# A change to a kernel

A Trainium2 kernel in raw Bass. Each change is traced through the code before it is run; then its result is given, and at the end why.

## The inputs

From the reference program:

~~~python
D_MODEL = 1024
BATCH = 1
SEQ = 256
DEPTH = 2
N_META = 16
D_RNN = D_MODEL
LRU_HEADS = 16
LRU_HEAD_DIM = D_RNN // LRU_HEADS
CONV_A = 4
LRU_C = 8.0
D_CONV = D_MODEL
CONV_B = 3
N_GROUPS = 4
EXPERTS_PER_GROUP = 8
N_EXPERTS = N_GROUPS * EXPERTS_PER_GROUP
TOP_K = 2
D_EXPERT = D_MODEL // 2
BLK = 128
N_MIXERS = 2
N_A_LAYERS = (DEPTH + 1) // 2
N_B_LAYERS = DEPTH // 2
ALPHA = (2.0 * DEPTH) ** 0.25
BETA = (8.0 * DEPTH) ** -0.25
LN_EPS = 1e-5
SSM_GROUP = 16
N_GROUPS_2 = D_MODEL // SSM_GROUP
SSM_STATE = 64
DT_MIN = 1e-3
DT_MAX = 1e-1
N_HEADS = 8
QK_NOPE = 128
QK_ROPE = 64
V_HEAD = 128
Q_LORA = 384
KV_LORA = 256
ROPE_THETA = 10000.0
Q_BLOCK = 128
SM_SCALE = (QK_NOPE + QK_ROPE) ** -0.5
NEG_INF = -1e30
D_FF = 4 * D_MODEL
N_A_LAYERS_2 = DEPTH // 2
N_B_LAYERS_2 = DEPTH - N_A_LAYERS_2
DN_ALPHA = (2 * DEPTH) ** 0.25
DN_BETA = (8 * DEPTH) ** -0.25
RMS_EPS = 1e-6
_drawn_inputs = setup_inputs
def setup_inputs(seed=0):
    out = dict(first_inputs(seed))
    for name, value in second_inputs(seed + 1).items():
        if name != "x":
            out[name + "_2"] = value
    return out
def setup_inputs(seed=0):
    import zlib
    import numpy as np
    out = dict(_drawn_inputs(seed))
    spreads = {}
    factors = {'lru_conv_b': 3.752,
     'lru_b_a': 8.0,
     'lru_b_i': 8.0,
     'moe_b_group': 8.0,
     'moe_b_expert': 7.02,
     'ssm_lam_re_2': 64.0,
     'ssm_lam_im_2': 45.768,
     'ssm_log_dt_2': 46.848,
     'ssm_b_re_2': 63.936,
     'ssm_b_im_2': 64.0,
     'ssm_c_re_2': 64.0,
     'ssm_c_im_2': 64.0,
     'kv_norm_g_2': 8.0,
     'q_norm_g_2': 8.0}
    for name, (base, spread) in spreads.items():
        noise = np.random.default_rng([zlib.crc32(name.encode()), seed]).standard_normal(out[name].shape)
        drawn = base * np.exp(spread * noise) if base else spread * noise
        out[name] = __import__('jax').numpy.asarray(drawn.astype(out[name].dtype))
    for name, factor in factors.items():
        out[name] = (out[name] * factor).astype(out[name].dtype)
    return out
~~~

## The kernel

This version passes the check below. Parts that the changes do not touch are left out, as marked.

~~~python
from contextlib import ExitStack
import math
import numpy as np
import concourse.bass as bass
from concourse import mybir
F32 = mybir.dt.float32
I32 = mybir.dt.int32
U32 = mybir.dt.uint32
ALU = mybir.AluOpType
ACT = mybir.ActivationFunctionType
AX = mybir.AxisListType
P = 128
D = 1024
DC = D // P
NMETA = 16
SEQ = 256
T = NMETA + SEQ
# ... lines 18 to 21 left out
NG, EPG = 4, 8
NE = NG * EPG
# ... lines 24 to 38 left out
HEADS, NOPE, ROPE, VH = 8, 128, 64, 128
QL, KVL = 384, 256
SM_SCALE = (NOPE + ROPE) ** -0.5
DFF = 4 * D
# ... lines 43 to 49 left out
def first_and_second_block(nc, a, out):
    rot_dram = nc.dram_tensor("s5_rotations", [4, P, SLOT], F32).ap()
    ctx = ExitStack()
    with ctx:
# ... lines 54 to 96 left out
        def S(name):
            name = shared.get(name, name)
            if name not in sems:
                sems[name] = nc.alloc_semaphore(name)
            return sems[name]
        def nth(name, count):
            return S(name), base.get(name, 0) + count
# ... lines 104 to 108 left out
        rowb = sb("rowb", [P, D])
        multi = sb("multi", [P, 3072])
        ident = sb("ident", [P, P])
        ones = sb("ones", [P, P])
        before = sb("before", [P, P])
        par = sb("par", [P, DC, 14])
        w_route = sb("w_route", [P, 2, DC, NG + NE])
        b_route = sb("b_route", [1, 2, NG + NE])
        iota_e = sb("iota_e", [P, P])
        slot_ids = sb("slot_ids", [P, NE + 1])
# ... lines 119 to 122 left out
        eps_t = sb("eps_t", [P, 3])
# ... lines 124 to 132 left out
        ps = ctx.enter_context(nc.psum_tensor("ps", [P, 8, 512], F32))
# ... lines 134 to 138 left out
        meta_d = rowb[:, P:2 * P].rearrange("p (c t) -> p c t", c=DC)
        meta_acc = rowb[:, 2 * P:2 * P + 64].rearrange("p (a t) -> p a t", a=4)
        flat = tmp_a[0:4, T:2 * T]
        one_hot = rowb[:, 0:3 * P].rearrange("p (b s) -> p b s", b=3)
# ... lines 143 to 148 stand in the diff
        def cols(w, c0, n):
            return w[:, c0:c0 + n].rearrange("(k p) n -> p k n", p=P)
# ... lines 151 to 153 left out
        def add(name, source, over):
            plan.append((name, source, over))
# ... lines 156 to 165 left out
        for hf in range(2):
# ... lines 167 to 173 left out
        for hf in range(2):
# ... lines 175 to 177 left out
        def add_mlp(layer):
            for j in range(8):
                add(f"ff1_{layer}_{j}", cols(a["w_ff1_2"][layer], 512 * j, 512), (f"ff_proj{layer}", 4 * j + 4))
            add_rows(f"ff2_{layer}_", a["w_ff2_2"][layer], 8, f"mlp{layer}", 2)
        add_mlp(0)
        add("kv_a", cols(a["kv_w_a_2"], 0, KVL + ROPE), ("latent", 3))
# ... lines 184 to 190 stand in the diff
        turns = [0] * NSLOT
        holder = [None] * NSLOT
# ... lines 193 to 213 left out
        for name, _, over in plan:
# ... lines 215 to 224 left out
        def slot_wait(eng, name):
            eng.wait_ge(loaded[place[name]], 16 * (turn[name] + 1))
        def slot_view(name, k, n):
            return ring[:, place[name], 0:k * n].rearrange("p (k n) -> p k n", k=k)
        def region(start, *shape):
# ... lines 230 to 234 left out
                return v.rearrange("p (a b) -> p a b", a=shape[0])
            if len(shape) == 3:
                return v.rearrange("p (a b c) -> p a b c", a=shape[0], b=shape[1])
            return v
        PAD_A = CONV_A - 1
        w_gates = region(0, 2, DC, LHD)
        lru_x = region(1024, DC, T + PAD_A)
        lru_c = region(3224, DC, T)
        lru_y = region(5400, DC, T)
        lru_r = region(7576, DC, T)
        lru_i = region(9752, DC, T)
# ... lines 246 to 251 left out
        sc_z = region(1300, DC, SEQ)
# ... lines 253 to 265 left out
        s5_y = region(0, DC, SEQ)
# ... lines 267 to 277 left out
        ff = region(0, DFF // P, SEQ)
        qnT = region(0, HEADS, SEQ)
        knT = region(2048, HEADS, SEQ)
        val = region(4096, 2, HEADS * VH)
        qrT = region(6144, HEADS // 2, SEQ)
        krT = region(7168, SEQ)
        oT = region(7424, HEADS, SEQ)
        ckv = region(9472, 2, KVL + ROPE)
        cq = region(10112, 2, QL)
        ckvT = region(10880, KVL // P, SEQ)
        cqT = region(11392, QL // P, SEQ)
# ... lines 289 to 296 left out
        sq_sum = region(14592, 64)
        rope_u = region(14656, 512)
# ... lines 299 to 301 left out
        g_kv = region(15200, KVL)
        g_q = region(15456, QL)
        qr_rot_b = [qr_rot, qr_in]
        kr2 = region(15840, 2, 2, ROPE)
# ... lines 306 to 319 left out
        def _(sp):
# ... lines 321 to 417 left out
        def _(pool):
            step = [0]
            def link(ins):
                step[0] += 1
                ins.then_inc(S("pool_step"), 1)
                pool.wait_ge(*nth("pool_step", step[0]))
# ... lines 424 to 512 left out
        def _(pe):
# ... lines 514 to 527 left out
            def project(name, c, bank, t0, n, sem_):
                w = slot_view(name, DC, 512)
                for k in range(DC):
                    mm = pe.matmul(ps[:, bank, 0:n], w[:, k, P * c:P * c + P], hT[:, k, t0:t0 + n],
                                   start=(k == 0), stop=(k == DC - 1))
                mm.then_inc(S(sem_), 1)
            def project_part(name, c, bank, at, t0, n):
                w = slot_view(name, DC, 512)
                for k in range(DC):
# ... lines 537 to 543 stand in the diff
                    t0 = BLOCKS[b][0] - t_off
# ... lines 545 to 550 stand in the diff
                    return mm
                for p_ in range(last - 1):
                    slot_wait(pe, pieces[p_])
                    for b in blocks:
                        mm = piece(p_, b)
                    mm.then_inc(S(f"{n}_piece"), 1)
                for b in blocks:
                    slot_wait(pe, pieces[last - 1])
# ... lines 559 to 564 stand in the diff
                for k in range(DC):
                    for q in range(4):
                        mm = pe.matmul(ps[32 * q:32 * q + 32, bank, 0:256].rearrange("p (u n) -> p u n", u=2),
# ... lines 568 to 597 left out
            def s5_constants(k):
# ... lines 599 to 610 left out
                if k >= 8:
                    pe.wait_ge(*nth("s5_cm", 4 * (k - 8) + 4))
                    pe.wait_ge(*nth("prep_out", k - 5))
# ... lines 614 to 619 stand in the diff
                def logits(i):
                    b = blocks[i]
                    t0, m = BLOCKS[b]
                    out_ = ps[0:m, 7, 36 * i:36 * i + 36]
                    for k in range(DC):
                        pe.matmul(out_, hT[:, k, t0:t0 + m], w_route[:, l, k, :], start=(k == 0 and b == 1), stop=False,
                                  skip_group_check=True)
                    return pe.matmul(out_, ones[0:1, 0:m], b_route[0:1, l, :], start=False, stop=(i == nb - 1),
                                     skip_group_check=True)
                if l == 0:
# ... lines 630 to 635 stand in the diff
                        logits(i - 1)
                        if l == 0:
# ... lines 638 to 643 stand in the diff
                    mm = pe.matmul(ps[:, 6, 32 * d_:32 * nb], (before if d_ == 0 else ones)[:, :], o[:, 0:32 * (nb - d_)],
                                   start=(d_ == 0), stop=(d_ == nb - 1), skip_group_check=True)
                mm.then_inc(S(f"ranks{l}"), 1)
                for j in range(nb):
# ... lines 648 to 653 stand in the diff
                pe.wait_ge(*nth(f"choices_ready{l}", 1))
                for i, b in enumerate(blocks):
                    m = BLOCKS[b][1]
                    at = BLOCKS[b][0] - (0 if l == 0 else NMETA)
# ... lines 658 to 717 left out
                with pe.If(rounds > 1):
                    pe.wait_ge(*nth(f"y_ready{l}", NE))
                    with pe.Fori(1, rounds) as r:
                        with pe.Fori(0, NE) as e:
                            n = (r - 1) * NE + e
                            pe.wait_ge(*nth(f"more_slots{l}", n + 1))
                            dispatch(blocks, 0, DC, 6, CAP).then_inc(S(f"more_dispatched{l}"), 1)
# ... lines 725 to 728 left out
                            pe.transpose(ps[:, 4, 256:256 + P], hid[0], ident[:, :]).then_inc(S(f"more_hid_turned{l}"), 1)
                            pe.wait_ge(*nth(f"more_hidT{l}", n + 1))
                            down(hidT[0], 4, ring[:, 2, :]).then_inc(S(f"more_used{l}"), 1)
# ... lines 732 to 737 stand in the diff
            for c in range(DC):
                mm = pe.transpose(ps[:, 7, 14 * c:14 * c + 14], rowb[0:14, P * c:P * c + P], ident[0:14, 0:14])
            mm.then_inc(S("par_turned"), 1)
            pe.wait_ge(*nth("x_hT", 6))
            def lru_gates(m):
                pe.wait_ge(*nth("lru_conv", m + 1))
                if m >= 2:
                    pe.wait_ge(*nth("lru_sig", m - 1))
# ... lines 746 to 751 left out
            for j in range(16):
                if j >= 4:
                    pe.wait_ge(*nth("lru_evac", j - 3))
                name = ("lru_x0", "lru_x1", "lru_y0", "lru_y1")[j // 4]
                if j % 4 == 0:
                    slot_wait(pe, name)
                project(name, j % 4, 2 + j % 4, 0, T, "lru_proj")
                if j == 1:
                    pe.wait_ge(*nth("gates_loaded", 64))
                    pe.wait_ge(*nth("par_ready", 1))
                if 2 <= j < 10:
# ... lines 763 to 770 stand in the diff
                pe.matmul(ps[:, 4 if name == "meta_sum" else 5, 0:NMETA], ones[:, :], meta_acc[:, 0 if name == "meta_sum" else 1, :],
                          start=True, stop=True).then_inc(S("meta_summed" if name == "meta_sum" else "meta_squared"), 1)
            t_first = NMETA - (CONV_B - 1)
            def sc_first(i):
# ... lines 775 to 778 left out
                for c, kind in enumerate(("cg", "v", "bg")):
                    slot_wait(pe, f"sc_{kind}0")
# ... lines 781 to 790 left out
            for m in range(1, DC):
                for i, kind in enumerate(("cg", "v", "bg")):
                    name = f"sc_{kind}{m // 4}"
                    if m % 4 == 0:
                        slot_wait(pe, name)
                    if m >= 2:
                        pe.wait_ge(*nth("sc_z", m - 1))
# ... lines 798 to 805 stand in the diff
            pe.wait_ge(*nth("maps_ready", 1))
# ... lines 807 to 819 left out
            def s5_out(s0):
# ... lines 821 to 823 left out
                if s0 % 4 == 0 and m >= 2:
                    pe.wait_ge(*nth("s5_y", m - 1))
                if s0 == 0:
                    pe.wait_ge(*nth("s5_ncre", 1))
                for term in range(4):
                    for s in (s0, s0 + 1):
                        c = slice(32 * (s % 4), 32 * (s % 4) + 32)
                        q1, q2 = s5_q1[s % 4], s5_q2[s % 4]
                        left, right = ((mp[:, 2, m, c], q1[:, 0, :]), (s5_ncre[:, m, c], q2[:, 1, :]),
                                       (mp[:, 3, m, c], q1[:, 1, :]), (mp[:, 3, m, c], q2[:, 0, :]))[term]
                        mm = pe.matmul(ps[c, 4 + m % 2, 0:SEQ], left, right, start=(term == 0), stop=(term == 3),
                                       skip_group_check=True)
# ... lines 836 to 843 left out
            for m in range(DC):
                for i, kind in enumerate("vg"):
                    name = f"glu_{kind}{m // 4}"
                    if m % 4 == 0:
                        slot_wait(pe, name)
                    if m >= 2:
                        pe.wait_ge(*nth("glu_done", m - 1))
                    w = slot_view(name, DC, 512)
                    for k in range(DC):
# ... lines 853 to 860 stand in the diff
                    transposes(before_, [1, 2], f"{before_}_normed", only=i)
                    slot_wait(pe, name)
                    pe.wait_ge(*nth(f"{before_}_hT", 2 * i + 2))
                    for c in range(4):
                        mm = project_part(name, c, 2 + c, P * i, NMETA + P * i, P)
                        if i == 1:
                            mm.then_inc(S(f"ff_proj{layer}"), 1)
            def mlp(layer, before_):
                ff_first(layer, before_)
                for c in range(4, DFF // P):
                    name = f"ff1_{layer}_{c // 4}"
                    if c % 4 == 0:
                        slot_wait(pe, name)
# ... lines 874 to 881 stand in the diff
                pe.wait_ge(*nth("mlp0_hT", 2 * b + 2))
                for name, n, bank in (("kv_a", KVL + ROPE, 2), ("q_a", QL, 4)):
                    slot_wait(pe, name)
                    w = slot_view(name, DC, n)
# ... lines 886 to 889 left out
            pe.wait_ge(*nth("kv_normed", 2))
            for k in range(KVL // P):
# ... lines 892 to 904 stand in the diff
            for h in range(HEADS):
                for k in range(2):
                    mm = pe.matmul(ps[:, 2 + h // 2, SEQ * (h % 2):SEQ * (h % 2) + SEQ], wkv[:, k, h, 0:NOPE], ckvT[:, k, :],
# ... lines 908 to 913 stand in the diff
                    bank = (7, 0, 1, 6)[2 * b + hh]
                    for k in range(2):
# ... lines 916 to 925 stand in the diff
                for k in range(3):
                    mm = pe.matmul(ps[:, 2 + h // 2, SEQ * (h % 2):SEQ * (h % 2) + SEQ], w[:, k, h % 4, 0:NOPE], cqT[:, k, :],
# ... lines 928 to 955 stand in the diff
                if u >= 4:
                    pe.wait_ge(*nth("score_max", u - 3))
                n = P * (b + 1)
                r = slice(64 * (h % 2), 64 * (h % 2) + 64)
# ... lines 960 to 970 left out
            def weigh(u):
                h, b = u // 2, u % 2
                pe.wait_ge(*nth("probT", u + 1))
                if h >= 2 and b == 0:
                    pe.wait_ge(*nth("oT", h - 1))
# ... lines 976 to 980 left out
            for u in range(2 * HEADS + 4):
                if u < 2 * HEADS:
                    scores(u)
                if 3 <= u < 2 * HEADS + 3:
# ... lines 985 to 992 stand in the diff
            A = nc.scalar.activation
            step = [0]
            def link(ins):
                step[0] += 1
                ins.then_inc(S("act_step"), 1)
                act.wait_ge(*nth("act_step", step[0]))
            def evac_turned(n, blocks, bank=0, only=None):
                for i, b in enumerate(blocks):
# ... lines 1001 to 1003 left out
                    for h in range(2):
                        j = 2 * i + h
                        act.wait_ge(*nth(f"{n}_turned", j + 1))
                        A(hT[:, 4 * h:4 * h + 4, t0:t0 + m], ps[:, bank + j % 2, :].rearrange("p (c n) -> p c n", c=4)[:, :, 0:m],
                          ACT.Copy).then_inc(S(f"{n}_hT"), 1)
            def deviations(n, only=None):
                for i, b in enumerate(ln_blocks[n]):
# ... lines 1011 to 1014 left out
                    A(mean_var[0:m, i, 2:3], mean_var[0:m, i, 1:2], ACT.Sqrt, bias=eps_t[0:m, 0:1]).then_inc(S(f"{n}_sd"), 1)
            def s5_constants(k):
                if k == 2:
# ... lines 1018 to 1022 left out
                    A(pre[0:SG, 8, :], pre[0:SG, 7, :], ACT.Sin, scale=0.5).then_inc(S("p_sin"), 1)
# ... lines 1024 to 1026 left out
                    A(pre[0:SG, 10, :], pre[0:SG, 10, :], ACT.Sin, scale=-1.0, bias=eps_t[0:SG, 1:2]).then_inc(S("p_sin"), 1)
            def moe(l):
# ... lines 1029 to 1034 stand in the diff
                rt = tmp_a[:, :]
                A(rt[:, 16:16 + 4 * nb], rt[:, 0:4 * nb], ACT.Exp).then_inc(S(f"gexp{l}"), 1)
# ... lines 1037 to 1043 left out
                A(flat[:, 0:nt], ps[0:4, 4, 0:nt], ACT.Copy).then_inc(S(f"choices_flat{l}"), 1)
                act.wait_ge(*nth(f"choices_spread{l}", 1))
                A(spread[:, :, 0:nt], ps[:, 0:4, 0:nt], ACT.Copy).then_inc(S(f"spread_out{l}"), 1)
                for e in range(NE):
# ... lines 1048 to 1051 left out
                    A(hidT[b], ps[:, 4 + b, 256:256 + P], ACT.Copy).then_inc(S(f"hidT_ready{l}"), 1)
# ... lines 1053 to 1057 left out
                    if l == 0 and e == 0:
                        act.wait_ge(*nth("meta_turned", 1))
                        A(meta_h[:, :, :], ps[:, 6, 0:DC * NMETA].rearrange("p (c t) -> p c t", c=DC), ACT.Copy).then_inc(S("meta_out"), 1)
# ... lines 1061 to 1063 left out
                with act.If(rounds > 1):
                    with act.Fori(1, rounds) as r:
                        with act.Fori(0, NE) as e:
# ... lines 1067 to 1073 left out
                            A(hidT[0], ps[:, 4, 256:256 + P], ACT.Copy).then_inc(S(f"more_hidT{l}"), 1)
                act.end_ifs()
                deviations(f"ffn{l}", only=0)
                if l == 0:
                    act.wait_ge(*nth("meta_squared", 1))
                    A(meta_acc[:, 2, :], ps[:, 5, 0:NMETA], ACT.Sqrt, scale=1.0 / D, bias=eps_t[:, 0:1]).then_inc(S("meta_sd"), 1)
# ... lines 1080 to 1084 left out
            A(soft[:, 1, :], soft[:, 0, :], ACT.Exp, scale=-1.0).then_inc(S("lam_exp"), 1)
            def lru_gate_act(m):
                act.wait_ge(*nth("lru_gated", m + 1))
                A(lru_r[:, m, :], ps[:, m % 2, 0:T], ACT.Sigmoid, bias=par[:, m, 5:6]).then_inc(S("act_r"), 1)
                A(lru_i[:, m, :], ps[:, 6 + m % 2, 0:T], ACT.Sigmoid, bias=par[:, m, 6:7]).then_inc(S("lru_sig"), 1)
                act.wait_ge(*nth("act_r", m + 1))
                A(lru_r[:, m, :], lru_r[:, m, :], ACT.Tanh, scale=soft[:, 4, m:m + 1]).then_inc(S("lru_tanh"), 1)
            for j in range(DC):
                act.wait_ge(*nth("lru_proj", j + 1))
                A(lru_x[:, j, PAD_A:PAD_A + T], ps[:, 2 + j % 4, 0:T], ACT.Copy).then_inc(S("lru_evac"), 1)
                if j == 2:
                    act.wait_ge(*nth("soft", 1))
                if j >= 2:
# ... lines 1098 to 1113 stand in the diff
                act.wait_ge(*nth("rot_turns", g + 1))
                A(rot[b][:, :, 0, :], rot[b][:, :, 1, :], ACT.Abs).then_inc(S("rot_abs"), 1)
                act.wait_ge(*nth("rot_abs", g + 1))
                A(rot[b][:, :, 0, :], rot[b][:, :, 0, :], ACT.Sin, scale=-2 * PI_IN, bias=eps_t[:, 1:2]).then_inc(S("rot_ready"), 1)
                A(rot[b][:, :, 1, :], rot[b][:, :, 1, :], ACT.Sin, scale=2 * PI_IN).then_inc(S("rot_ready"), 1)
            for m in range(DC):
# ... lines 1120 to 1122 left out
                A(sc_cg[m % 2], ps[:, SC_BANKS[m % 2][0], 0:TC], ACT.Copy).then_inc(S("sc_cg_out"), 1)
# ... lines 1124 to 1129 left out
            A(s5_ncre, maps[:, 2], ACT.Copy, scale=-1.0).then_inc(S("s5_ncre"), 1)
            for m in range(DC):
                act.wait_ge(*nth("s5_y", m + 1))
                A(s5_g[:, m, :], s5_y[:, m, :], ACT.Gelu_apprx_tanh).then_inc(S("s5_g"), 1)
            for m in range(DC):
                act.wait_ge(*nth("glu_proj", m + 1))
                if m >= 2:
                    act.wait_ge(*nth("glu_done", m - 1))
                A(s5_sig[m % 2], ps[:, 2 * (m % 2) + 1, 0:SEQ], ACT.Sigmoid).then_inc(S("glu_sig"), 1)
            def mlp(layer, before_):
                for i in range(2):
                    deviations(before_, only=i)
                    evac_turned(before_, [1, 2], only=i)
                for c in range(DFF // P):
                    act.wait_ge(*nth(f"ff_proj{layer}", c + 1))
                    A(ff[:, c, :], ps[:, 2 + c % 4, 0:SEQ], ACT.Relu).then_inc(S(f"ff_relu{layer}"), 1)
            mlp(0, "s5")
            for i in range(2):
                deviations("mlp0", only=i)
                evac_turned("mlp0", [1, 2], only=i)
            act.wait_ge(*nth("angles", 1))
# ... lines 1151 to 1153 left out
            A(cos_t, angk, ACT.Sin, scale=-1.0, bias=eps_t[:, 1:2]).then_inc(S("a_tab"), 1)
            for b in range(2):
# ... lines 1156 to 1186 stand in the diff
                if u < 2 * HEADS:
                    n = P * (u % 2 + 1)
                    act.wait_ge(*nth("score_max", u + 1))
                    A(prob[u % 4][:, 0:n], prob[u % 4][:, 0:n], ACT.Exp, bias=sq_sum[:, 16 + u:17 + u], scale=1.0,
                      accum_out=sq_sum[:, 32 + u:33 + u]).then_inc(S("prob_exp"), 1)
                if u >= 3:
                    v = u - 3
                    act.wait_ge(*nth("prob_turned", v + 1))
                    A(probT[v % 2][:, 0:v % 2 + 1, :], ps[:, 4 + v % 2, 0:P * (v % 2 + 1)].rearrange("p (c n) -> p c n", n=P),
                      ACT.Copy).then_inc(S("probT"), 1)
# ... lines 1197 to 1199 left out
        def _(dve):
            V = nc.vector
            step = [0]
            def link(ins):
                step[0] += 1
                ins.then_inc(S("dve_step"), 1)
                dve.wait_ge(*nth("dve_step", step[0]))
# ... lines 1207 to 1212 left out
            def normalised(n, i, b, write):
# ... lines 1214 to 1222 left out
                src, dst, bias = write(x, hres[0:m, b, :], bias_bc[0:m, :])
# ... lines 1224 to 1229 left out
            def mix_norm(n, write=plain):
                blocks = ln_blocks[n]
# ... lines 1232 to 1452 left out
            def moe(l):
                blocks = moe_blocks[l]
# ... lines 1455 to 1572 left out
            def lru_decay(m):
# ... lines 1574 to 1577 left out
                link(V.reciprocal(q, q))
            def lru_scan(m):
                q, t = lru_x[:, m, 0:T], lru_q[:, m, :]
                link(V.tensor_tensor(t, t, q, ALU.mult))
# ... lines 1582 to 1588 stand in the diff
                link(V.tensor_scalar(lru_c[:, m, :], lru_x[:, m, 0:T], par[:, m, 0:1], par[:, m, 4:5], ALU.mult, ALU.add))
                for k in range(1, CONV_A):
                    ins = V.scalar_tensor_tensor(out=lru_c[:, m, :], in0=lru_x[:, m, k:k + T], scalar=par[:, m, k:k + 1],
# ... lines 1592 to 1595 left out
                dve.wait_ge(*nth("lru_conv", m + 1))
                if m >= 3:
# ... lines 1598 to 1606 stand in the diff
                if g == 0:
                    dve.wait_ge(*nth("iota_t", 1))
# ... lines 1609 to 1635 left out
                V.tensor_tensor(sc_z[:, m, :], sc_a, ps[:, SC_BANKS[b][2], 0:SEQ], ALU.mult).then_inc(S("sc_z"), 1)
# ... lines 1637 to 1678 left out
                V.tensor_tensor(s5_y[:, m, :], s5_sig[m % 2], ps[:, 2 * (m % 2), 0:SEQ], ALU.mult).then_inc(S("glu_done"), 1)
            mix_norm("s5")
            def mlp(layer):
                for c in range(DFF // P):
                    dve.wait_ge(*nth(f"ff_relu{layer}", c + 1))
                    V.tensor_tensor(ff[:, c, :], ff[:, c, :], ff[:, c, :], ALU.mult).then_inc(S(f"ff_sq{layer}"), 1)
# ... lines 1685 to 1696 left out
            def rotate(x, dst, nh, b):
# ... lines 1698 to 1702 left out
                link(V.tensor_tensor(u[1], x[:, :, h:ROPE], s, ALU.mult))
                link(V.tensor_tensor(dst[:, :, 0:h], u[0], u[1], ALU.subtract))
# ... lines 1705 to 1721 stand in the diff
                V.tensor_copy(val[:, b, 512 * hh:512 * hh + 512], ps[:, (7, 0, 1, 6)[j], :]).then_inc(S("values_out"), 1)
            for b in range(2):
                dve.wait_ge(*nth("q_rope", b + 1))
                src = ps[:, (7, 0)[b], :].rearrange("p (h n) -> p h n", h=HEADS)
                rotate(src, qr_rot_b[b], HEADS, b).then_inc(S("q_rotated"), 1)
                dve.wait_ge(*nth("q_rotated", b + 1))
            dve.wait_ge(*nth("attn_left", 1))
            def mask_and_max(u):
# ... lines 1730 to 1740 left out
                V.tensor_reduce(sq_sum[:, 16 + u:17 + u], x[:, 0:n], AX.X, ALU.max, negate=True).then_inc(S("score_max"), 1)
# ... lines 1742 to 1757 left out
                    V.tensor_copy(oT[:, h, :], ps[:, 6 + h % 2, 0:SEQ]).then_inc(S("oT"), 1)
# ... lines 1759 to 1778 left out
~~~

## The check

Each version is built for the chip and then run in the instruction-level simulator with its race detector on. The run must end, and the outputs must be finite and agree with the reference within bounds. A version can fail by a data race, a semaphore race, a deadlock, NaN or inf, wrong values, a read of memory that it has not written, or a refusal by the build. The simulator fills memory that was never written with NaN and refuses most reads of bytes that still belong to an earlier tile.

## Change 1, to the kernel above

~~~diff
--- before.py
+++ after.py
@@ -143,6 +143,7 @@
         meta_w = [rowb[:, 384 + 64 * b:448 + 64 * b].rearrange("p (q t) -> p q t", q=4) for b in range(2)]
         silu = [rowb[:, 512 + 128 * b:640 + 128 * b] for b in range(2)]
         hid = [rowb[:, 768 + 128 * b:896 + 128 * b] for b in range(2)]
+        quad_sum, meta_quads = rowb[:, 0:NMETA], multi[:, 2048:3072]
         y_out = [multi[:, 2048 + 256 * b:2304 + 256 * b] for b in range(2)]
         hidT = [multi[:, 2560 + 128 * b:2688 + 128 * b] for b in range(2)]
         loaded = [S(f"slot{s}_loaded") for s in range(NSLOT)]
@@ -184,7 +185,7 @@
         add("q_a", cols(a["q_w_a_2"][0], 0, QL), ("latent", 4))
         add("kv_b", rows(a["kv_w_b_2"], 0, KVL), ("values", 4))
         for j in range(2):
-            add(f"q_b{j}", cols(a["q_w_b_2"][0], 768 * j, 768), ("q_rope", 2))
+            add(f"q_b{j}", cols(a["q_w_b_2"][0], 768 * j, 768), ("queries", 2 * j + 2))
         add_rows("attn_out", a["attn_w_o_2"][0], 2, "mla", 2)
         add_mlp(1)
         place, turn, at = {}, {}, 0
@@ -537,7 +538,7 @@
                     mm = pe.matmul(ps[:, bank, at:at + n], w[:, k, P * c:P * c + P], hT[:, k, t0:t0 + n],
                                    start=(k == 0), stop=(k == DC - 1))
                 return mm
-            def rows_out(n, blocks, pieces, left, t_off):
+            def rows_out(n, blocks, pieces, left, t_off, ready, between=None):
                 last = len(pieces) - 1
                 def piece(p_, b):
                     m = BLOCKS[b][1]
@@ -545,6 +546,8 @@
                     w = slot_view(pieces[p_], 4, D)
                     for k in range(4):
                         kk = 4 * p_ + k
+                        if b == blocks[0]:
+                            pe.wait_ge(*nth(ready, kk + 1))
                         for hf in range(2):
                             mm = pe.matmul(ps[0:m, 2 + 2 * b + hf, :], left[:, kk, t0:t0 + m],
                                            w[:, k, 512 * hf:512 * hf + 512], start=(kk == 0), stop=(kk == 4 * last + 3))
@@ -559,6 +562,8 @@
                     mm = piece(last - 1, b)
                     if b == blocks[-1]:
                         mm.then_inc(S(f"{n}_piece"), 1)
+                    if between and b == blocks[0]:
+                        between()
                     slot_wait(pe, pieces[last])
                     piece(last, b).then_inc(S(f"{n}_mixed"), 1)
             def gate_up(x, bank, gu):
@@ -614,6 +619,9 @@
                     for n in range(4):
                         mm = pe.transpose(ps[:, 6, P * n:P * n + P], s5_cm[n], ident[:, :])
                     mm.then_inc(S("s5_cm_turned"), 1)
+            def keep_busy(n):
+                for _ in range(n):
+                    pe.matmul(ps[:, 5, 0:288], before[:, :], w_route[:, 1, :, :].rearrange("p k n -> p (k n)"), start=True, stop=True)
             def moe(l):
                 blocks = moe_blocks[l]
                 nb = len(blocks)
@@ -630,6 +638,8 @@
                     pe.wait_ge(*nth("route_loaded", 16 * 8))
                     pe.wait_ge(*nth("consts", 6))
                 for i in range(nb):
+                    if blocks[i] == 2:
+                        keep_busy(3)
                     transposes(f"mix{l}", blocks, f"mix{l}_normed", only=i)
                     if blocks[i] == 2:
                         pe.wait_ge(*nth(f"mix{l}_hT", 2 * i))
@@ -638,6 +648,7 @@
                             logits(0)
                 pe.wait_ge(*nth(f"mix{l}_hT", 2 * nb))
                 logits(nb - 1).then_inc(S(f"logits{l}"), 1)
+                keep_busy(10)
                 pe.wait_ge(*nth(f"choice{l}", 1))
                 o = rowb[:, 800:800 + 32 * nb]
                 for d_ in range(nb):
@@ -648,6 +659,7 @@
                     mm = pe.matmul(ps[:, 7, P:P + 32], ones[:, :], o[:, 32 * j:32 * j + 32], start=(j == 0), stop=(j == nb - 1),
                                    skip_group_check=True)
                 mm.then_inc(S(f"totals{l}"), 1)
+                keep_busy(10)
                 pe.wait_ge(*nth(f"slots_of_tokens{l}", 1))
                 for h in range(2):
                     dispatch(blocks, 4 * h, 4, 6 - h, P).then_inc(S(f"dispatched{l}"), 1)
@@ -732,6 +744,7 @@
                             pe.wait_ge(*nth(f"more_y{l}", n + 1))
                             combine(l, weights_t[0], y_out[0], meta_w[0], False).then_inc(S(f"more_combined{l}"), 1)
                 pe.end_ifs()
+                keep_busy(10)
             pe.wait_ge(*nth("ident", 1))
             transposes("x", [0, 1, 2], None)
             pe.wait_ge(*nth("vectors_loaded", 16 * 9))
@@ -763,8 +776,23 @@
                     lru_gates(j - 2)
             pe.wait_ge(*nth("lru_evac", 16))
             pe.wait_ge(*nth("lru_sig", DC))
-            pe.wait_ge(*nth("lru_z", DC))
-            rows_out("mix0", [0, 1, 2], ["lru_out0", "lru_out1"], lru_y, 0)
+            for j in range(2):
+                slot_wait(pe, f"lru_out{j}")
+                w = slot_view(f"lru_out{j}", 4, D)
+                for hf in range(2):
+                    for q in range(4):
+                        if hf == 0:
+                            pe.wait_ge(*nth("lru_z", 4 * j + q + 1))
+                        mm = pe.matmul(ps[32 * q:32 * q + 32, 2 + hf, :], lru_y[:, 4 * j + q, 0:32], w[:, q, 512 * hf:512 * hf + 512],
+                                       start=(j == 0), stop=(j == 1), skip_group_check=True)
+            mm.then_inc(S("meta_quads"), 1)
+            def meta_rows_out():
+                pe.wait_ge(*nth("quads_out", 2))
+                pe.wait_ge(*nth("quad_sum", 1))
+                for hf in range(2):
+                    mm = pe.matmul(ps[0:NMETA, 2 + hf, :], quad_sum, meta_quads[:, 512 * hf:512 * hf + 512], start=True, stop=True)
+                mm.then_inc(S("mix0_mixed"), 1)
+            rows_out("mix0", [1, 2], ["lru_out0", "lru_out1"], lru_y, 0, "lru_z", meta_rows_out)
             moe(0)
             for name in ("meta_sum", "meta_square"):
                 pe.wait_ge(*nth(name, 1))
@@ -798,8 +826,7 @@
                     bank = SC_BANKS[m % 2][i]
                     t0, n = (t_first, TC) if kind != "bg" else (NMETA, SEQ)
                     project(name, m % 4, bank, t0, n, f"sc_{kind}")
-            pe.wait_ge(*nth("sc_z", DC))
-            rows_out("mix1", [1, 2], ["sc_out0", "sc_out1"], sc_z, NMETA)
+            rows_out("mix1", [1, 2], ["sc_out0", "sc_out1"], sc_z, NMETA, "sc_z")
             moe(1)
             transposes("ffn1", [1, 2], "ffn1_normed", bank=6)
             pe.wait_ge(*nth("ffn1_hT", 4))
@@ -853,8 +880,7 @@
                         mm = pe.matmul(ps[:, 2 * (m % 2) + i, 0:SEQ], w[:, k, P * (m % 4):P * (m % 4) + P], s5_g[:, k, :],
                                        start=(k == 0), stop=(k == DC - 1))
                 mm.then_inc(S("glu_proj"), 1)
-            pe.wait_ge(*nth("glu_done", DC))
-            rows_out("s5", [1, 2], ["s5_out0", "s5_out1"], s5_y, NMETA)
+            rows_out("s5", [1, 2], ["s5_out0", "s5_out1"], s5_y, NMETA, "glu_done")
             def ff_first(layer, before_):
                 name = f"ff1_{layer}_0"
                 for i in range(2):
@@ -874,8 +900,7 @@
                     if c >= 4:
                         pe.wait_ge(*nth(f"ff_relu{layer}", c - 3))
                     project(name, c % 4, 2 + c % 4, NMETA, SEQ, f"ff_proj{layer}")
-                pe.wait_ge(*nth(f"ff_sq{layer}", DFF // P))
-                rows_out(f"mlp{layer}", [1, 2], [f"ff2_{layer}_{j}" for j in range(8)], ff, NMETA)
+                rows_out(f"mlp{layer}", [1, 2], [f"ff2_{layer}_{j}" for j in range(8)], ff, NMETA, f"ff_sq{layer}")
             mlp(0, "s5")
             for b in range(2):
                 transposes("mlp0", [1, 2], "mlp0_normed", only=b)
@@ -892,13 +917,6 @@
                 for b in range(2):
                     mm = pe.transpose(ps[:, 0, 256 * k + P * b:256 * k + P * b + P], ckv[:, b, P * k:P * k + P], ident[:, :])
             mm.then_inc(S("ckv_turned"), 1)
-            pe.wait_ge(*nth("q_normed", 2))
-            for k in range(2):
-                for b in range(2):
-                    mm = pe.transpose(ps[:, 1, 256 * k + P * b:256 * k + P * b + P], cq[:, b, P * k:P * k + P], ident[:, :])
-            for b in range(2):
-                mm = pe.transpose(ps[:, 6, P * b:P * b + P], cq[:, b, 2 * P:3 * P], ident[:, :])
-            mm.then_inc(S("cq_turned"), 1)
             pe.wait_ge(*nth("ckvT", 1))
             slot_wait(pe, "kv_b")
             wkv = slot_view("kv_b", 2, HEADS * (NOPE + VH)).rearrange("p k (h n) -> p k h n", h=HEADS)
@@ -908,6 +926,13 @@
                                    start=(k == 0), stop=(k == 1), skip_group_check=True)
                 if h % 2:
                     mm.then_inc(S("keys"), 1)
+            pe.wait_ge(*nth("q_normed", 2))
+            for k in range(2):
+                for b in range(2):
+                    mm = pe.transpose(ps[:, 1, 256 * k + P * b:256 * k + P * b + P], cq[:, b, P * k:P * k + P], ident[:, :])
+            for b in range(2):
+                mm = pe.transpose(ps[:, 6, P * b:P * b + P], cq[:, b, 2 * P:3 * P], ident[:, :])
+            mm.then_inc(S("cq_turned"), 1)
             pe.wait_ge(*nth("cqT", 1))
             for b in range(2):
                 for hh in range(2):
@@ -916,10 +941,34 @@
                         mm = pe.matmul(ps[:, bank, :].rearrange("p (h n) -> p h n", h=4), ckvT[:, k, P * b:P * b + P],
                                        wkv[:, k, 4 * hh:4 * hh + 4, NOPE:NOPE + VH], start=(k == 0), stop=(k == 1))
                     mm.then_inc(S("values"), 1)
+            for b in range(2):
+                bank = (7, 0)[b]
+                pe.wait_ge(*nth("values_out", b + 1))
+                for hh in range(2):
+                    slot_wait(pe, f"q_b{hh}")
+                    w = slot_view(f"q_b{hh}", 3, 768).rearrange("p k (h n) -> p k h n", h=4)
+                    for k in range(3):
+                        mm = pe.matmul(ps[:, bank, 256 * hh:256 * hh + 256].rearrange("p (h n) -> p h n", h=4),
+                                       cqT[:, k, P * b:P * b + P], w[:, k, :, NOPE:NOPE + ROPE],
+                                       start=(k == 0), stop=(k == 2), skip_group_check=True)
+                mm.then_inc(S("q_rope"), 1)
+            def rope_turned():
+                for b in range(2):
+                    pe.wait_ge(*nth("q_rotated", b + 1))
+                    pe.wait_ge(*nth("values_out", 4))
+                    for g in range(4):
+                        mm = pe.transpose(ps[:, (1, 6)[b], P * g:P * g + P], qr_rot_b[b].rearrange("p h n -> p (h n)")[:, P * g:P * g + P],
+                                          ident[:, :])
+                    mm.then_inc(S("qr_turned"), 1)
+                pe.wait_ge(*nth("k_rotated", 2))
+                pe.wait_ge(*nth("q_rotated", 1))
+                for b in range(2):
+                    mm = pe.transpose(ps[:, 7, P * b:P * b + P], kr2[:, b].rearrange("p a n -> p (a n)"), ident[:, :])
+                mm.then_inc(S("kr_turned"), 1)
             for h in range(HEADS):
                 name = f"q_b{h // 4}"
-                if h % 4 == 0:
-                    slot_wait(pe, name)
+                if h == HEADS - 2:
+                    rope_turned()
                 w = slot_view(name, 3, 768).rearrange("p k (h n) -> p k h n", h=4)
                 if h % 2 == 0:
                     pe.wait_ge(*nth("keys_out", h // 2 + 1))
@@ -928,28 +977,6 @@
                                    start=(k == 0), stop=(k == 2), skip_group_check=True)
                 if h % 2:
                     mm.then_inc(S("queries"), 1)
-            for b in range(2):
-                bank = (7, 0)[b]
-                pe.wait_ge(*nth("values_out", b + 1))
-                for hh in range(2):
-                    w = slot_view(f"q_b{hh}", 3, 768).rearrange("p k (h n) -> p k h n", h=4)
-                    for k in range(3):
-                        mm = pe.matmul(ps[:, bank, 256 * hh:256 * hh + 256].rearrange("p (h n) -> p h n", h=4),
-                                       cqT[:, k, P * b:P * b + P], w[:, k, :, NOPE:NOPE + ROPE],
-                                       start=(k == 0), stop=(k == 2), skip_group_check=True)
-                mm.then_inc(S("q_rope"), 1)
-            for b in range(2):
-                pe.wait_ge(*nth("q_rotated", b + 1))
-                pe.wait_ge(*nth("values_out", 4))
-                for g in range(4):
-                    mm = pe.transpose(ps[:, (1, 6)[b], P * g:P * g + P], qr_rot_b[b].rearrange("p h n -> p (h n)")[:, P * g:P * g + P],
-                                      ident[:, :])
-                mm.then_inc(S("qr_turned"), 1)
-            pe.wait_ge(*nth("k_rotated", 2))
-            pe.wait_ge(*nth("q_rotated", 1))
-            for b in range(2):
-                mm = pe.transpose(ps[:, 7, P * b:P * b + P], kr2[:, b].rearrange("p a n -> p (a n)"), ident[:, :])
-            mm.then_inc(S("kr_turned"), 1)
             pe.wait_ge(*nth("attn_left", 1))
             def scores(u):
                 h, b = u // 2, u % 2
@@ -985,8 +1012,7 @@
                     turn(u - 3)
                 if u >= 4:
                     weigh(u - 4)
-            pe.wait_ge(*nth("oT", HEADS))
-            rows_out("mla", [1, 2], ["attn_out0", "attn_out1"], oT, NMETA)
+            rows_out("mla", [1, 2], ["attn_out0", "attn_out1"], oT, NMETA, "oT")
             mlp(1, "mla")
         @block.scalar
         def _(act):
@@ -1029,6 +1055,10 @@
                 blocks = moe_blocks[l]
                 nb = len(blocks)
                 nt = T if l == 0 else SEQ
+                if l == 0:
+                    act.wait_ge(*nth("meta_quads", 1))
+                    for hf in range(2):
+                        A(meta_quads[:, 512 * hf:512 * hf + 512], ps[:, 2 + hf, :], ACT.Copy).then_inc(S("quads_out"), 1)
                 deviations(f"mix{l}")
                 evac_turned(f"mix{l}", blocks)
                 act.wait_ge(*nth(f"glog{l}", 1))
@@ -1098,16 +1128,16 @@
                     lru_gate_act(j - 2)
             for j in range(DC, 2 * DC):
                 act.wait_ge(*nth("lru_proj", j + 1))
-                A(lru_y[:, j - DC, :], ps[:, 2 + j % 4, 0:T], ACT.Copy).then_inc(S("lru_evac"), 1)
+                A(lru_y[:, j - DC, :], ps[:, 2 + j % 4, 0:T], ACT.Copy if j < DC + 4 else ACT.Gelu_apprx_tanh)\
+                    .then_inc(S("lru_evac"), 1)
                 if j < DC + 2:
                     lru_gate_act(j - 2)
                 if j == DC + 2:
                     act.wait_ge(*nth("lru_tanh", DC))
                     A(lru_q[:, :, :], lru_r[:, :, :], ACT.Sqrt).then_inc(S("lru_sqrt"), 1)
-                if j >= DC + 3 and (j - DC) % 4 == 3:
-                    c = slice(j - DC - 3, j - DC + 1)
+                if j == DC + 3:
                     act.wait_ge(*nth("lru_evac", j + 1))
-                    A(lru_y[:, c, :], lru_y[:, c, :], ACT.Gelu_apprx_tanh).then_inc(S("lru_gelu"), 1)
+                    A(lru_y[:, 0:4, :], lru_y[:, 0:4, :], ACT.Gelu_apprx_tanh).then_inc(S("lru_gelu"), 1)
             moe(0)
             def rotations(g):
                 b = g % 2
@@ -1156,31 +1186,34 @@
                 for i, (bank, n, full, dst) in enumerate(((2, KVL, KVL + ROPE, ckv), (4, QL, QL, cq))):
                     act.wait_ge(*nth("latent", 2 * b + i + 1))
                     A(dst[:, b, :], ps[:, bank + b, 0:full], ACT.Copy).then_inc(S("latent_out"), 1)
-                    A(rope_u[:, 0:n], ps[:, bank + b, 0:n], ACT.Square, accum_out=sq_sum[:, 2 * i + b:2 * i + b + 1])\
+                    A(val[:, 0, 0:n], ps[:, bank + b, 0:n], ACT.Square, accum_out=sq_sum[:, 2 * i + b:2 * i + b + 1])\
                         .then_inc(S("latent_sq"), 1)
                     act.wait_ge(*nth("latent_sq", 2 * b + i + 1))
-            for i, n in enumerate((KVL, QL)):
-                A(sq_sum[:, 4 + 2 * i:6 + 2 * i], sq_sum[:, 2 * i:2 * i + 2], ACT.Sqrt, scale=1.0 / n, bias=eps_t[:, 2:3])\
-                    .then_inc(S("latent_rms"), 1)
+                    if b == 1:
+                        A(sq_sum[:, 4 + 2 * i:6 + 2 * i], sq_sum[:, 2 * i:2 * i + 2], ACT.Sqrt, scale=1.0 / n, bias=eps_t[:, 2:3])\
+                            .then_inc(S("latent_rms"), 1)
             act.wait_ge(*nth("ckv_turned", 1))
             A(ckvT, ps[:, 0, :].rearrange("p (k n) -> p k n", k=2), ACT.Copy).then_inc(S("ckvT"), 1)
+            for j in range(4):
+                act.wait_ge(*nth("keys", j + 1))
+                A(knT[:, 2 * j:2 * j + 2, :], ps[:, 2 + j, :].rearrange("p (h n) -> p h n", h=2), ACT.Copy).then_inc(S("keys_out"), 1)
             act.wait_ge(*nth("cq_turned", 1))
             A(cqT[:, 0:2, :], ps[:, 1, :].rearrange("p (k n) -> p k n", k=2), ACT.Copy).then_inc(S("cqT_a"), 1)
             A(cqT[:, 2, :], ps[:, 6, 0:256], ACT.Copy).then_inc(S("cqT_a"), 1)
             act.wait_ge(*nth("cqT_a", 2))
             act.sem_inc(S("cqT"), 1)
+            def qr_evac():
+                for b in range(2):
+                    act.wait_ge(*nth("qr_turned", b + 1))
+                    A(qrT[:, :, P * b:P * b + P], ps[:, (1, 6)[b], :].rearrange("p (g n) -> p g n", g=4), ACT.Copy)\
+                        .then_inc(S("queries_out"), 1)
+                act.wait_ge(*nth("kr_turned", 1))
+                A(krT, ps[:, 7, 0:SEQ], ACT.Copy).then_inc(S("queries_out"), 1)
             for j in range(4):
-                act.wait_ge(*nth("keys", j + 1))
-                A(knT[:, 2 * j:2 * j + 2, :], ps[:, 2 + j, :].rearrange("p (h n) -> p h n", h=2), ACT.Copy).then_inc(S("keys_out"), 1)
-            for j in range(4):
+                if j == 3:
+                    qr_evac()
                 act.wait_ge(*nth("queries", j + 1))
                 A(qnT[:, 2 * j:2 * j + 2, :], ps[:, 2 + j, :].rearrange("p (h n) -> p h n", h=2), ACT.Copy).then_inc(S("queries_out"), 1)
-            for b in range(2):
-                act.wait_ge(*nth("qr_turned", b + 1))
-                A(qrT[:, :, P * b:P * b + P], ps[:, (1, 6)[b], :].rearrange("p (g n) -> p g n", g=4), ACT.Copy)\
-                    .then_inc(S("queries_out"), 1)
-            act.wait_ge(*nth("kr_turned", 1))
-            A(krT, ps[:, 7, 0:SEQ], ACT.Copy).then_inc(S("queries_out"), 1)
             act.wait_ge(*nth("queries_out", 7))
             act.sem_inc(S("attn_left"), 1)
             for u in range(2 * HEADS + 3):
@@ -1582,7 +1615,11 @@
                 V.tensor_scalar(q, q, 2.0, -1.0, ALU.mult, ALU.add)
                 link(V.scalar_tensor_tensor(out=t, in0=t, scalar=2.0, in1=lru_i[:, m, :], op0=ALU.mult, op1=ALU.mult))
                 link(V.tensor_tensor_scan(lru_c[:, m, :], q, t, 0.0, ALU.mult, ALU.add))
-                dve.wait_ge(*nth("lru_gelu", m // 4 + 1))
+            def lru_out(m):
+                if m < 4:
+                    dve.wait_ge(*nth("lru_gelu", 1))
+                else:
+                    dve.wait_ge(*nth("lru_evac", DC + m + 1))
                 V.tensor_tensor(lru_y[:, m, :], lru_y[:, m, :], lru_c[:, m, :], ALU.mult).then_inc(S("lru_z"), 1)
             for m in range(DC):
                 dve.wait_ge(*nth("lru_evac", m + 1))
@@ -1598,9 +1635,15 @@
                     lru_decay(m - 3)
             for m in range(DC - 3, DC):
                 lru_decay(m)
+            V.tensor_scalar(quad_sum, iota_e[:, 0:NMETA], slot_ids[:, NE:NE + 1], None, ALU.is_equal).then_inc(S("quad_sum"), 1)
             dve.wait_ge(*nth("lru_sqrt", 1))
             for m in range(DC):
                 lru_scan(m)
+                if m == 3:
+                    for c in range(4):
+                        lru_out(c)
+            for m in range(4, DC):
+                lru_out(m)
             moe(0)
             def prep_turns(g):
                 b = g % 2
@@ -1705,17 +1748,20 @@
                 V.tensor_tensor(u[0], x[:, :, 0:h], s, ALU.mult)
                 link(V.tensor_tensor(u[1], x[:, :, h:ROPE], c, ALU.mult))
                 return V.tensor_tensor(dst[:, :, h:ROPE], u[0], u[1], ALU.add)
-            dve.wait_ge(*nth("latent_rms", 2))
-            dve.wait_ge(*nth("latent_out", 4))
-            link(V.reciprocal(sq_sum[:, 8:12], sq_sum[:, 4:8]))
-            for i, (x, n, g, sem_) in enumerate(((ckv, KVL, g_kv, "kv_normed"), (cq, QL, g_q, "q_normed"))):
+            def latent_norm(i):
+                x, n, g, sem_ = ((ckv, KVL, g_kv, "kv_normed"), (cq, QL, g_q, "q_normed"))[i]
+                dve.wait_ge(*nth("latent_rms", i + 1))
+                dve.wait_ge(*nth("latent_out", 3 + i))
+                link(V.reciprocal(sq_sum[:, 8 + 2 * i:10 + 2 * i], sq_sum[:, 4 + 2 * i:6 + 2 * i]))
                 for b in range(2):
                     V.scalar_tensor_tensor(out=x[:, b, 0:n], in0=x[:, b, 0:n], scalar=sq_sum[:, 8 + 2 * i + b:9 + 2 * i + b],
                                            in1=g, op0=ALU.mult, op1=ALU.mult).then_inc(S(sem_), 1)
+            latent_norm(0)
             dve.wait_ge(*nth("a_tab", 3))
             for b in range(2):
                 link(rotate(ckv[:, b:b + 1, KVL:KVL + ROPE], kr2[:, b, 0:1, :], 1, b))
                 V.tensor_copy(kr2[:, b, 1, :], kr2[:, b, 0, :]).then_inc(S("k_rotated"), 1)
+            latent_norm(1)
             for j in range(4):
                 dve.wait_ge(*nth("values", j + 1))
                 b, hh = j // 2, j % 2
~~~

### Trace

**1. The diff, in order.**
- Names: `quad_sum` = `rowb[:, 0:16]`, `meta_quads` = `multi[:, 2048:3072]`.
- Plan: `q_b{j}` is released on `queries` 2j+2 instead of `q_rope` 2.
- `rows_out`: new `ready` and `between` arguments. The wait is per `kk`, for the first block only.
- `keep_busy`: dummy matmuls into bank 5, columns 0:288, at four places in `moe`.
- mix0: block 0 goes through quadrants in banks 2 and 3, with `meta_quads`, `quads_out` and `quad_sum`.
- mix1, s5, mlp and mla: the whole wait before `rows_out` goes, and the semaphore name is passed instead.
- Attention: the cq transposes move behind the keys, `q_rope` moves before the queries, and the rope transposes move in at h = 6.
- ACT: quads copies, per-chunk Gelu, Square scratch in `val`, split `latent_rms`, reordered evacuations.
- DVE: `lru_out`, `quad_sum`, `latent_norm`.

**2. Release of q_b.** `queries` rises at h = 1, 3, 5, 7. The last read of `q_b0` is h = 3, giving 2; of `q_b1`, h = 7, giving 4. The rope reads now come earlier on PE. The removed `slot_wait` is replaced by `slot_wait(pe, f"q_b{hh}")` in the rope loop. This closes.

**3. mix0 quads.** Before them PE waits `lru_evac` 16, so banks 2 to 5 are evacuated. With j = 0, q = 0 the output is partitions 0:32 of bank 2 and the wait is `lru_z` 1; with j = 1, q = 3 the wait is 8. Each quadrant has its own `start=(j == 0)`, which clears only that bank and quadrant. ACT copies both banks after `meta_quads` 1. `meta_rows_out` waits `quads_out` 2 and `quad_sum` 1 before it overwrites banks 2 and 3. The increments of `mix0_mixed` come in the order block 0, 1, 2. The ordering closes.

**4. quad_sum's sources.** DVE reads `iota_e` and `slot_ids[:, NE:NE+1]`. Their writers and any earlier DVE wait are in lines left out, as is the content of column NE. This stays undecided.

**5. keep_busy.** Does bank 5 still hold mix block 1? The call before block 2 follows `transposes(..., only=i)` for block 1, which is tied to `mix{l}_normed`; the norm that reads banks 4 and 5 precedes it as far as printed. Operands are `before` and `w_route`, 8·36 = 288 columns, within a bank. For l = 0 the waits on `route_loaded` and `consts` stand in front. The last call follows the expert loop, whose combine lines are left out. No printed line shows a clash.

**6. lru on DVE.** `lru_out(0..3)` waits `lru_gelu` 1. For m = 4 the wait is `lru_evac` 13, for m = 7 it is 16, matching j = 12 and 15. `lru_z` rises in the order of m. The counts agree.

**7. rows_out for mlp: which banks, and who still reads them?** The first block is b = 1, so `ps[0:m, 2 + 2 * b + hf, :]` is bank 4 for hf = 0 and bank 5 for hf = 1. Before that, `project(name, c % 4, 2 + c % 4, NMETA, SEQ, ...)` puts c = 28, 29, 30, 31 in banks 2, 3, 4, 5. ACT reads them with `A(ff[:, c, :], ps[:, 2 + c % 4, 0:SEQ], ACT.Relu)`, which raises `ff_relu`.

At c = 31 PE waits `ff_relu` c − 3 = 28, which covers c = 0..27 only. So when `project(31)` has been issued, the reads of c = 28..31 are not ordered with anything later on PE.

Formerly `pe.wait_ge(*nth(f"ff_sq{layer}", DFF // P))` stood here. The DVE square of c waits `ff_relu` c+1, so `ff_sq` 32 implied all 32 PSUM reads were over. That wait is removed.

Now `rows_out` runs with p_ = 0, b = 1, k = 0: it waits `slot_wait(pe, "ff2_0_0")`, then `ff_sq0` ≥ 1, met long before since `ff_relu` 28 is itself only a bound on ACT. Neither involves c = 30 or 31. The first matmul has `start=True` and writes all 512 columns of bank 4, where c = 30 may still be read; the next writes bank 5, where c = 31 lies.

**8. Could anything else order them?** The slot wait covers a weight load. The printed ff1 pieces release a slot on `ff_proj`, a PE count, not on a relu. `ff_sq` 31 and 32 are awaited only at kk = 30 and 31, in pieces after banks 4 and 5 were begun. Timing does not help for c = 31: its Relu can start only after the last matmul of `project(31)`, while PE issues the bank 4 and bank 5 matmuls directly behind when weights are in. The Trainium skill's page on PSUM says that a TensorE write and a ScalarE read on one bank and quadrant are not arbitrated and raise a collision. Nothing orders this pair.

**9. The other callers.**
- mix1: PE's last wait in the loop is `sc_z` 6, and banks 4 and 5 start after `sc_z` 1. Six banks are in `SC_BANKS`, whose line is left out; if 4 or 5 is among them, the same race comes earlier.
- s5: glu uses banks 0 to 3 and `rows_out` 4 to 7, so it is disjoint.
- mla: banks 4 and 5 hold turned probabilities, and `weigh` waited `probT` 16. This closes.
- mix0: `lru_evac` 16 stands before it, so it is safe.

**10. Attention reorder.** The Square scratch `val` lies at 4096, inside the old `ff`, which PE has finished reading before `latent` exists. `latent_rms` 1 follows `latent_sq` 3, and DVE waits `latent_out` 3, the second kv copy. `q_rope` in banks 7 and 0 waits `values_out` 1 and 2. Rope transposes in banks 1, 6 and 7 wait `values_out` 4 and `q_rotated`. ACT runs `qr_evac` before queries 4, as PE does. `queries_out` still reaches 7. No cycle appears.

**11. Weighing.** The fault carried by printed lines is the missing order between ACT's Relu reads of banks 4 and 5 (c = 30, 31) and the `ff2` matmuls in mlp 0, again in mlp 1. It holds on every schedule as an unordered pair, and mix1 may show the same kind sooner. Wrong values would be only its consequence; the race detector should speak first. The forecast is a data race on a PSUM bank.

Verdict before the run: it fails with a data race (chance of passing: 5 in 100).

### Result

The version failed with a data race.

~~~text
PsumBankConflict: PSUM bank conflict (core 0): PE WRITE(ps) and the earlier Activation READ(ps) both use PSUM bank 4, partitions 0-31, and nothing orders them: the earlier instruction is Activation instruction #180 and engine PE is only synchronized with Activation instructions through #176.
Prior Instruction I-9069 : ACT Activation wait:S[gated]>=13 out=[dt.float32@work_set:[[16384, 128], [1, 258]]] in=[dt.float32@ps_set+2048:[[4096, 128], [1, 258]], 0, 1, 0] func=ActivationFunctionType.Copy  update:S[evacuated]++1
Current Instruction I-4311 :  PE Matmult wait:S[left_ready]>=9 out=[dt.float32@ps_set+2048:[[4096, 128], [1, 512]]] in=[dt.float32@ring_set:[[24576, 128], [1, 512]], dt.float32@work_set+1300:[[16384, 128], [1, 128]]] start_tensor_calc=True stop_tensor_calc=False tile_size=(128, 128) tile_position=(0, 0) 
~~~

## Trying a fix

Step 9 foresaw this at mix1: sc_z 1 is left_ready 9, and the bank 4 matmul overtakes the 258-column Copy, #180, beyond PE's #176. PE needs sc_z 8, the removed wait, before writing any output. Step 7 names the same slip in mlp; ff_relu 32 covers its Relu reads there.

~~~diff
--- before.py
+++ after.py
@@ -827,4 +827,5 @@
                     t0, n = (t_first, TC) if kind != "bg" else (NMETA, SEQ)
                     project(name, m % 4, bank, t0, n, f"sc_{kind}")
+            pe.wait_ge(*nth("sc_z", DC))
             rows_out("mix1", [1, 2], ["sc_out0", "sc_out1"], sc_z, NMETA, "sc_z")
             moe(1)
@@ -901,4 +902,5 @@
                         pe.wait_ge(*nth(f"ff_relu{layer}", c - 3))
                     project(name, c % 4, 2 + c % 4, NMETA, SEQ, f"ff_proj{layer}")
+                pe.wait_ge(*nth(f"ff_relu{layer}", DFF // P))
                 rows_out(f"mlp{layer}", [1, 2], [f"ff2_{layer}_{j}" for j in range(8)], ff, NMETA, f"ff_sq{layer}")
             mlp(0, "s5")
~~~

At mix1, `sc_z` 8 again puts every projection read before the first output matmul. In mlp, `ff_relu` 32 puts c = 30 and 31 before banks 4 and 5, while the squares keep their waits per chunk. Both counts are reached without PE's later work, so no cycle arises. The remaining risk is a hidden fault after mix1, in the second moe or the reordered attention, whose left-out lines cannot be checked. Chance of passing: 82 in 100.

The patched version passed the check.

The run confirms that both waits together leave no reported conflict; it tests neither alone, and it was not on a chip. The patch cures the fault, but at mix1 `sc_z` 8 ends the per-chunk overlap. "PE needs sc_z 8" is not shown: before the first output matmuls only the last readers of banks 4 and 5 must be covered, and whether an earlier wait would do turns on `SC_BANKS`, which is left out. mlp keeps its `ff_sq` waits per chunk.

## Why change 1 failed

The Trainium skill's PSUM page gives the rule: a TensorE write and a ScalarE read of one bank and quadrant must be ordered, whichever operand the matmul reads. Before the change, the whole waits on `sc_z` and `ff_sq` ordered those reads as well as the left operand. A chip would be exposed too: the page gives an unarbitrated collision and wrong read data if the two overlap.

The trace in hindsight. Step 9 held the reported site, left conditional because `SC_BANKS` is not printed. The result settles that bank 4 is among them.

Steps 7 and 8 built the forecast on a second site, mlp's c = 30 and 31. Their counts hold, but the failing run stopped earlier, so this pair was not reached; the patched version orders it. Step 7 goes too far in saying that the reads of c = 28..31 are not ordered with anything later on PE: as step 8 says, `ff_sq` 31 and 32 are awaited at kk = 30 and 31, and what PE issues after those waits is ordered. Its "met long before" for `ff_sq0` ≥ 1 is not shown either, since `ff_relu` 28 does not bound DVE's squares; the race does not need it. Step 11's "mix1 may show the same kind sooner" is what occurred.

Steps 4 and 5 stayed open on left-out lines; the patched version keeps that code and passes.

To carry over. When one wait for all results is split into a wait per operand chunk, list what else the old wait ordered: for each PSUM bank the matmuls overwrite, find the wait, ahead of the first overwrite, that covers its last access by another engine.
